# Rescheduling of the Fourier-half weight combinations and of the row-pair differences in the seven-product block multiply

A Trainium2 kernel in Tile, reviewed for correctness before it was run.

## The reference

~~~python
import jax, jax.numpy as jnp
from jax import lax
import numpy as np
D_MODEL = 1024
BATCH = 1
SEQ = 256
DEPTH = 1
DEC_BATCH = 1
DEC_SEQ = 2048
PAST_LEN = 128
GRID_W = 64
WIN_ROWS = 8
WIN_COLS = 16
NA_HEADS = 8
NA_HEAD_DIM = D_MODEL // 16
NA_WIDTH = NA_HEADS * NA_HEAD_DIM
F_GROUPS = 8
F_GROUP_DIM = D_MODEL // 16
F_WIDTH = F_GROUPS * F_GROUP_DIM
MIX_WIDTH = NA_WIDTH + F_WIDTH
IN_WIDTH = 4 * NA_WIDTH + 2 * F_WIDTH
Q_BLOCK_COLS = 16
N_COL_BLOCKS = GRID_W // Q_BLOCK_COLS
K_SLAB_COLS = 2 * Q_BLOCK_COLS
RMS_EPS = 1e-6
NEG_INF = -1e30
kernel_name = 'hybrid_na_fourier_encoder'
def rms_norm(x, g):
    xf = x.astype(jnp.float32)
    inv = lax.rsqrt(jnp.mean(xf * xf, axis=-1, keepdims=True) + RMS_EPS)
    return (xf * inv * g.astype(jnp.float32)).astype(x.dtype)
def _column_geometry():
    q_cols = np.arange(GRID_W).reshape(N_COL_BLOCKS, Q_BLOCK_COLS)
    win_start = np.clip(q_cols - WIN_COLS // 2, 0, GRID_W - WIN_COLS)
    slab_start = np.clip(np.arange(N_COL_BLOCKS) * Q_BLOCK_COLS - WIN_COLS // 2,
                         0, GRID_W - K_SLAB_COLS)
    slab_cols = slab_start[:, None] + np.arange(K_SLAB_COLS)[None, :]
    kc = slab_cols[:, None, :]
    valid = (kc >= win_start[:, :, None]) & (kc < win_start[:, :, None] + WIN_COLS)
    col_off = np.clip(kc - q_cols[:, :, None] + WIN_COLS - 1, 0, 2 * WIN_COLS - 2)
    return slab_cols, valid, col_off
def neighbourhood_attention(q, k, v, rpb):
    b, s, _ = q.shape
    rows = s // GRID_W
    kr = min(WIN_ROWS, rows)
    slab_cols, valid, col_off = _column_geometry()
    to_grid = lambda t: t.reshape(b, rows, GRID_W, NA_HEADS, NA_HEAD_DIM)
    qg, kg, vg = to_grid(q), to_grid(k), to_grid(v)
    bias_table = rpb.astype(jnp.float32)
    scale = NA_HEAD_DIM ** -0.5
    def one_row(r):
        rs = jnp.clip(r - kr // 2, 0, rows - kr)
        q_row = lax.dynamic_index_in_dim(qg, r, axis=1, keepdims=False)
        q_blk = q_row.reshape(b, N_COL_BLOCKS, Q_BLOCK_COLS, NA_HEADS, NA_HEAD_DIM)
        k_slab = lax.dynamic_slice_in_dim(kg, rs, kr, axis=1)[:, :, slab_cols]
        v_slab = lax.dynamic_slice_in_dim(vg, rs, kr, axis=1)[:, :, slab_cols]
        logits = jnp.einsum('bjqhd,bijkhd->bhjqik', q_blk, k_slab).astype(jnp.float32) * scale
        row_off = rs + jnp.arange(kr) - r + WIN_ROWS - 1
        bias = bias_table[:, row_off[None, None, :, None], col_off[:, :, None, :]]
        logits = jnp.where(valid[:, :, None, :], logits + bias, NEG_INF)
        shp = logits.shape
        p = jax.nn.softmax(logits.reshape(shp[:4] + (kr * K_SLAB_COLS,)), axis=-1).reshape(shp)
        out = jnp.einsum('bhjqik,bijkhd->bjqhd', p.astype(v.dtype), v_slab)
        return out.reshape(b, GRID_W, NA_WIDTH)
    out = lax.map(one_row, jnp.arange(rows))
    return jnp.swapaxes(out, 0, 1).reshape(b, s, NA_WIDTH)
def fourier_mix(u, w_f, b_f):
    b, s, _ = u.shape
    ug = u.astype(jnp.float32).reshape(b, s, F_GROUPS, F_GROUP_DIM)
    spec = jnp.fft.fft2(ug, axes=(1, 3), norm='ortho')
    mixed = spec.real.reshape(b, s, F_WIDTH).astype(u.dtype)
    return mixed @ w_f + b_f
def encoder_layer(x, w_in, rpb, w_fourier, b_fourier, g_pre, g_na, g_f, w_out, g_post):
    h = rms_norm(x, g_pre)
    proj = h @ w_in
    q, k, v, z_a, u_f, z_f = jnp.split(
        proj, [NA_WIDTH, 2 * NA_WIDTH, 3 * NA_WIDTH, 4 * NA_WIDTH, 4 * NA_WIDTH + F_WIDTH], axis=-1)
    y_a = neighbourhood_attention(q, k, v, rpb)
    y_f = fourier_mix(u_f, w_fourier, b_fourier)
    mixed = jnp.concatenate([rms_norm(y_a, g_na) * jax.nn.silu(z_a),
                             rms_norm(y_f, g_f) * jax.nn.silu(z_f)], axis=-1)
    out = mixed @ w_out
    return x + rms_norm(out, g_post)
def setup_inputs(seed: int = 0) -> dict:
    key = jax.random.key(seed)
    ks = jax.random.split(key, 12)
    f32 = jnp.float32
    nrm = lambda k, shp: jax.random.normal(k, shp, f32)
    return {
        'x_prompt': nrm(ks[0], (BATCH, SEQ, D_MODEL)),
        'x_sample': nrm(ks[1], (DEC_BATCH, DEC_SEQ, D_MODEL)),
        'w_in': nrm(ks[2], (DEPTH, D_MODEL, IN_WIDTH)) * D_MODEL ** -0.5,
        'rpb': nrm(ks[3], (DEPTH, NA_HEADS, 2 * WIN_ROWS - 1, 2 * WIN_COLS - 1)) * 0.5,
        'w_fourier': nrm(ks[4], (DEPTH, F_WIDTH, F_WIDTH)) * F_WIDTH ** -0.5,
        'b_fourier': nrm(ks[5], (DEPTH, F_WIDTH)) * 0.01,
        'g_pre': 1.0 + 0.1 * nrm(ks[6], (DEPTH, D_MODEL)),
        'g_na': 1.0 + 0.1 * nrm(ks[7], (DEPTH, NA_WIDTH)),
        'g_f': 1.0 + 0.1 * nrm(ks[8], (DEPTH, F_WIDTH)),
        'w_out': nrm(ks[9], (DEPTH, MIX_WIDTH, D_MODEL)) * MIX_WIDTH ** -0.5,
        'g_post': 1.0 + 0.1 * nrm(ks[10], (DEPTH, D_MODEL)),
    }
def reference(x_prompt, x_sample, w_in, rpb, w_fourier, b_fourier, g_pre, g_na, g_f, w_out, g_post):
    y_prompt = x_prompt
    y_sample = x_sample
    for l in range(DEPTH):
        y_prompt = encoder_layer(y_prompt, w_in[l], rpb[l], w_fourier[l], b_fourier[l],
                                 g_pre[l], g_na[l], g_f[l], w_out[l], g_post[l])
        y_sample = encoder_layer(y_sample, w_in[l], rpb[l], w_fourier[l], b_fourier[l],
                                 g_pre[l], g_na[l], g_f[l], w_out[l], g_post[l])
    return (y_prompt, y_sample)
_drawn_inputs = setup_inputs
def setup_inputs(seed=0):
    import zlib
    import numpy as np
    out = dict(_drawn_inputs(seed))
    spreads = {}
    factors = {'b_fourier': 7.811}
    for name, (base, spread) in spreads.items():
        noise = np.random.default_rng([zlib.crc32(name.encode()), seed]).standard_normal(out[name].shape)
        drawn = base * np.exp(spread * noise) if base else spread * noise
        out[name] = __import__('jax').numpy.asarray(drawn.astype(out[name].dtype))
    for name, factor in factors.items():
        out[name] = (out[name] * factor).astype(out[name].dtype)
    return out
~~~

## The kernel before

This version passed the check below.

Parts that the change does not touch are left out, as marked.

~~~python
from collections import deque
from contextlib import ExitStack
import numpy as np
import concourse.bacc as bacc
import concourse.bass as bass
import concourse.tile as tile
from concourse import mybir
from concourse.bass_utils import run_bass_kernel_spmd
F32 = mybir.dt.float32
F32R = mybir.dt.float32r
AF = mybir.ActivationFunctionType
ALU = mybir.AluOpType
PSUM = bass.MemoryType.PSUM
DRAM = bass.MemoryType.DRAM
TP, TS = 256, 2048
T = TP + TS
D = 1024
KC = 8
NA = 512
EPS = 1e-6
BIG = 1e30
NCOL = 1168
NG = 13
NK = 16
BP = (3, 5)
NR = (11, 15, 15, 12)
K0 = (0, 4, 12, 20)
KW = (23, 31, 31, 24)
KC0 = (0, 8, 24, 40)
YB = 2
NS = 2
PB = 2
WB = 2
SQ = 288
VB = 3
MAN = {mybir.EngineType.Activation, mybir.EngineType.DVE, mybir.EngineType.Pool, mybir.EngineType.SP}
# ... lines 37 to 146 left out
def pbc(ap, n=128):
    return bass.AP(tensor=ap.tensor, offset=ap.offset, ap=[[0, n]] + [list(d) for d in ap.ap[1:]])
def mm3(nc, out, lh, ll, rh, rl, first, last):
    nc.tensor.matmul(out, lh, rh, start=first, stop=False)
    nc.tensor.matmul(out, lh, rl, start=False, stop=False)
    nc.tensor.matmul(out, ll, rh, start=False, stop=last)
def mm3x(nc, out, lh, ll, rh, rl, first, last):
    nc.tensor.matmul(out, lh, rh, start=first, stop=False)
    nc.tensor.matmul(out, ll, rh, start=False, stop=False)
    nc.tensor.matmul(out, lh, rl, start=False, stop=last)
def build(tc, A, O):
# ... lines 158 to 160 left out
    cst = es.enter_context(tc.tile_pool(name="cst", bufs=1))
    dr = es.enter_context(tc.tile_pool(name="dr", bufs=1, space=DRAM))
    qD = dr.tile([4, 128, T], F32, name="qD")
    kD = dr.tile([4, 128, T], F32, name="kD")
    vD = [dr.tile([32, w, 512], F32, name="vD%d" % i) for i, w in enumerate(KW)]
    vP = dr.tile([2, 4, 40, 512], F32, name="vP")
    zD = dr.tile([2, 512, T], F32, name="zD")
    ZD = dr.tile([128, 16, 512], F32, name="ZD")
    uD = dr.tile([TP, 512], F32, name="uD")
    vN, uN = [dr.tile([2, 32, 32, 512], F32, name=n) for n in ("vN", "uN")]
    sD = dr.tile([5, 128, 4, 512], F32, name="sD")
    xD = dr.tile([7, 128, 4, 512], F32, name="xD")
    ivD = dr.tile([18, 128], F32, name="ivD")
    oD = dr.tile([T, D], F32, name="oD")
    yD = dr.tile([2, 4, 128, T], F32, name="yD")
    woD = dr.tile([2, 4, 128, D], F32, name="woD")
    tD = [dr.tile([4, 128, 2, 80 * n], F32, name="tD%d" % n) for n in (11, 15, 12)]
    ident = cst.tile([128, 128], F32, name="ident")
    ones = cst.tile([128, 1], F32, name="ones")
    nc.vector.memset(ones, 1.0)
    epst = cst.tile([128, 1], F32, name="epst")
    nc.vector.memset(epst, EPS)
    gpre = cst.tile([128, KC], F32, name="gpre")
    gmix = cst.tile([128, KC], F32, name="gmix")
    bfs = cst.tile([128, 4], F32, name="bfs")
    invt = cst.tile([128, 18], F32, name="invt")
    invf = cst.tile([128, 18], F32, name="invf")
    inva = cst.tile([128, 18], F32, name="inva")
    dnyq = cst.tile([128, 3], F32, name="dnyq")
    cm = cst.tile([128, 2, 40], F32, name="cm")
    pf = ExitStack()
    gp = es.enter_context(tc.tile_pool(name="gp", bufs=NG))
    ph = ExitStack()
    csp = pf.enter_context(tc.tile_pool(name="csp", bufs=1))
    cs2 = csp.tile([128, 2, 64], F32, name="cs2")
    hp = ph.enter_context(tc.tile_pool(name="hp", bufs=1))
    st = ph.enter_context(tc.tile_pool(name="st", bufs=2))
    ps = es.enter_context(tc.tile_pool(name="ps", bufs=3, space=PSUM))
    mmc = [0]
    def mmt(n):
        x = mmc[0] % 5 > 2
        mmc[0] += 1
        return ps.tile([128, n], F32, tag="t" if x else "a", name="mm", bufs=2 if x else 3)
    onesq = hp.tile([128, 128], F32, name="onesq")
    csm = hp.tile([128, 80], F32, name="csm")
    rmask = hp.tile([128, 48], F32, name="rmask")
    nc.gpsimd.memset(onesq, 1.0)
    idle = ps.tile([128, 512], F32, tag="c", name="idle", bufs=1)
    for x in range(10):
        nc.tensor.matmul(idle[:, :128], onesq, onesq, start=True, stop=True)
    def gt(shape, dtype, name):
        return gp.tile(shape, dtype, tag="g", name=name)
# ... lines 213 to 216 left out
    US = [128, 2, 512]
    BS = [128, KC, 128]
    W = {"v": [], "u": []}
    wt = []
    wn = [0]
    def k8(dtype, name, shape=(128, 4, 512)):
        return hp.tile(list(shape), dtype, tag="k8", name=name, bufs=NK)
# ... lines 224 to 228 left out
    def split_w(m, src, ks=range(2)):
        for k in ks:
# ... lines 231 to 236 left out
            W[m].append((h, l))
    def fold_u(raw, t):
        gj = raw.rearrange("p k (g j) -> p k g j", j=64)
        hgs = t.rearrange("p k (h g s) -> p k h g s", h=2, s=32)
# ... lines 241 to 244 left out
    PL = [(None, b) for b in range(2)] + [(s, b) for s in range(NS) for b in range(2)]
# ... lines 246 to 264 left out
    def row_scales(c0, n):
        t, y, s = [st.tile([128, 8], F32, tag="r" + x, name="r" + x, bufs=1)[:, :n] for x in "tys"]
# ... lines 267 to 274 left out
    def iv_rows(c0, n):
        ivr[c0] = ps.tile([128, 128], F32, tag="c", name="ivt", bufs=1)[:n]
        nc.tensor.transpose(ivr[c0], invt[:, c0:c0 + n], ident)
    def iv_put(c0, n):
        t = st.tile([8, 128], F32, tag="ivr", name="ivr", bufs=1)[:n]
        nc.scalar.copy(t, ivr.pop(c0))
        nc.sync.dma_start(ivD[c0:c0 + n], t)
    def iv_get(c0, n):
        t = ivb[c0] = st.tile([128, 512], F32, tag="e", name="iv", bufs=6) if n == 2 else \
            hp.tile([128, 1024], F32, tag="vw", name="iv", bufs=3)
        nc.sync.dma_start(t[:, :128 * n],
                          ivD[c0:c0 + n].rearrange("(o c) p -> o (c p)", o=1).to_broadcast([128, 128 * n]))
    def p_mm(m, c, kps, kks=None):
        if (m, c) not in acc:
            acc[m, c] = ps.tile([128, 512], F32, tag="b", name="mm", bufs=2) if (m, c) == ("u", 2) else mmt(512)
# ... lines 290 to 293 left out
    def vu_out(m, c):
        s, b = PL[c]
        o = st.tile([128, 512], F32, tag="f", name=m + "o", bufs=3)
# ... lines 297 to 310 left out
    VC = ((0, 0, 0, 23, 0), (1, 0, 8, 24, 0), (1, 1, 0, 7, 24), (2, 0, 24, 8, 0), (2, 1, 0, 23, 8), (3, 1, 8, 24, 0))
# ... lines 312 to 315 left out
    def u_load(n2):
        t = uu_[n2] = hp.tile([128, 2, 512], F32R, tag="vw", name="ut", bufs=3)
# ... lines 318 to 323 left out
    def u_stage1(n2):
        t = uu_.pop(n2)
        pz = ps.tile([128, 512], F32, tag="b", name="pz", bufs=2)
# ... lines 327 to 382 left out
    RV, RU = [], []
# ... lines 384 to 400 left out
    def op_split(j):
        r = op_[j][1]
        h = op_[j][0] = [gt(US, F32R, "vh"), hp.tile([128, 2, 512], F32R, tag="vw", name="vh", bufs=3)]
# ... lines 404 to 413 left out
    def et(name):
        return st.tile([128, 512], F32, tag="e", name=name, bufs=6)
    def vu(sg, S, hooks):
# ... lines 417 to 423 left out
        for i, (j, s) in enumerate(seq):
# ... lines 425 to 445 left out
            else:
                o = st.tile([128, 512], F32, tag="f", name="vuo", bufs=3)
# ... lines 448 to 454 left out
    ASRC = ((0, 0), (0, 1), 1, 0, (1, 0), (1, 1), (0, 1))
# ... lines 456 to 493 left out
    mt = []
    def t_load(x):
        mt.extend(k8(F32, "mt", (128, 2048)) for y in range(2))
        nc.sync.dma_start(mt[0][:, :1200], A["tr"][x])
# ... lines 498 to 517 left out
    warm = cst.tile([128, 1], F32, name="warm")
    f1 = st.tile([128, 128], F32, name="f1", bufs=1)
    f1h = st.tile([128, 128], F32R, name="f1h", bufs=1)
    f1l = st.tile([128, 128], F32R, name="f1l", bufs=1)
    ssq = st.tile([128, 32], F32, name="ssq", bufs=1)
# ... lines 523 to 527 left out
    x0 = [hp.tile([128, 776], F32, tag="vw", name="x0", bufs=3)]
    x0.append(hp.tile([128, 768], F32, tag="vw", name="x0", bufs=3))
# ... lines 530 to 662 left out
    for b in range(16):
# ... lines 664 to 691 left out
        o = st.tile([128, 256], F32, tag="f", name="f", bufs=3)
# ... lines 693 to 737 left out
    for i in range(16):
# ... lines 739 to 753 left out
        o = [st.tile([128, 1024], F32, tag="f", name="f", bufs=3) for x in range(2)]
        uu = {}
        def e_(name):
            uu[name] = st.tile([128, 512], F32, tag="e", name=name, bufs=6)
# ... lines 758 to 871 left out
    kp = es.enter_context(tc.tile_pool(name="kp", bufs=2, side="right"))
    tp = es.enter_context(tc.tile_pool(name="tp", bufs=1, side="right"))
    tp.tile([128, 8], F32, name="pad")
    jl = es.enter_context(tc.tile_pool(name="jl", bufs=3, side="right"))
    pq_ = ExitStack()
    sqp = pq_.enter_context(tc.tile_pool(name="sqp", bufs=1, side="right"))
    sqs = sqp.tile([128, T], F32, name="sqs")
    ab = pf.enter_context(tc.tile_pool(name="ab", bufs=1))
    ptb = [ps.tile([128, 512], F32, tag="t", name="ptb", bufs=2) for i in range(2)]
    pg = ExitStack()
    sm = pg.enter_context(tc.tile_pool(name="smF", bufs=1))
    nw = sm.tile([32, 512], F32, name="nw")
    nc.gpsimd.memset(nw, 0.0)
    f256 = sm.tile([128, 2, 258], F32, name="f256")
    nc.sync.dma_start(f256, A["f256"])
    up = sm.tile([128, 2, 512], F32, name="up")
    nc.sync.dma_start(up, uD.rearrange("(t p) c -> p t c", p=128))
    ABH, ABL = [ab.tile([128, 4, NCOL], F32R, name="ab" + x) for x in "hl"]
    a32 = ab.tile([96, NCOL], F32R, name="a32")
    w32 = ab.tile([96, 512], F32R, name="w32")
# ... lines 892 to 895 left out
    def split_32(view, src, pool=True, r=0):
# ... lines 897 to 901 left out
        else:
            nc.scalar.copy(view(a32[32:64]), src)
    def dft(p, c, pairs):
        cols = slice(256, 512, 8) if c == 4 else slice(c * 128, c * 128 + 128)
        for x, (z, d) in enumerate(pairs):
            nc.tensor.matmul(p, z[:, cols], d, start=x == 0, stop=x == len(pairs) - 1)
    zt = {}
    def z_mm(gq):
        for x in range(2):
# ... lines 911 to 915 left out
            zt[gq, x] = sm.tile([128, 512], F32, tag="zt", name="zt", bufs=4)
            (nc.scalar.copy if x and gq else nc.vector.tensor_copy)(zt[gq, x], ptb[x])
    def z_turn(gq):
        for j in range(2):
            p = ps.tile([128, 4, 128], F32, tag="a", name="pab")
# ... lines 921 to 925 left out
    def z_32(*qs):
        p = ps.tile([64, 4, 64], F32, tag="c", name="pab", bufs=1)
# ... lines 928 to 933 left out
    def z_nyq():
        p = ps.tile([128, 8], F32, tag="b", name="pny", bufs=2)
# ... lines 936 to 942 left out
    def z_pr():
        for m in range(3):
            p = ptb[m][:, :258].rearrange("p (c x) -> p c x", c=2) if m < 2 else \
                ps.tile([32, 4, 64], F32, tag="c", name="pup", bufs=1).rearrange("p a b -> p (a b)")[:, :129]
# ... lines 947 to 954 left out
    PQ = {}
    def pq(m):
        h, l = PQ[m] = gt([128, 2, 512], F32R, "pqh"), gt([128, 2, 512], F32R, "pql")
        for c in range(2):
            p = ps.tile([128, 512], F32, tag="b", name="ppq", bufs=2)
# ... lines 960 to 965 left out
            nq_ = sm.tile([128, 512], F32, name="nq", bufs=2)
            nc.scalar.copy(nq_, p)
            nc.gpsimd.dma_start(nw[16 * c:16 * c + 16:4], nq_[::32])
            nc.scalar.activation(h[:, c], p, AF.Copy, scale=dnyq[:, 2:3])
            nc.vector.scalar_tensor_tensor(out=l[:, c], in0=p, scalar=dnyq[:, 2:3], in1=f_(h[:, c]),
                                           op0=ALU.mult, op1=ALU.subtract)
# ... lines 972 to 989 left out
    KQ = T // 4
    def load_k(pr):
        kh = kp.tile([128, T], F32R, tag="kh", name="kh")
        kl = kp.tile([128, T], F32R, tag="kl", name="kl")
# ... lines 994 to 997 left out
    def split_k(kk, x, pool=False):
        ts = slice(x * KQ, (x + 1) * KQ)
        (nc.gpsimd.tensor_copy if pool else nc.scalar.copy)(kk[0][:, ts], kk[1][:, ts].bitcast(F32))
        nc.gpsimd.tensor_tensor(out=kk[1][:, ts], in0=kk[1][:, ts].bitcast(F32), in1=kk[0][:, ts].bitcast(F32),
                                op=ALU.subtract)
    TB = {}
    def load_t(pr, kind):
        t = TB[pr, kind] = tp.tile([128, 2400], F32, tag="tb", name="tb", bufs=2)
# ... lines 1006 to 1011 left out
    def mask_p(pr):
        v = TB[pr, 0][:, :640].rearrange("p (b x c) -> p b x c", b=2, c=40)
        nc.gpsimd.tensor_tensor(out=v, in0=cm.unsqueeze(2).to_broadcast([128, 2, 8, 40]), in1=v, op=ALU.subtract)
    def group(pr, i):
        if i == 0:
# ... lines 1017 to 1021 left out
    def prep(g):
        pr, ts = g["pr"], g["ts"]
        g["qh"] = jl.tile([128, 256], F32R, tag="qh", name="qh", bufs=4)
        g["ql"] = jl.tile([128, 256], F32R, tag="ql", name="ql", bufs=4)
# ... lines 1026 to 1032 left out
    def prep_v(g):
        cs = slice(g["pr"] * 128, g["pr"] * 128 + 128)
        g["v"] = jl.tile([128, 7, 128], F32, tag="v", name="v", bufs=VB)
        g["ch"], j = [], 0
        for b, (c0, w) in enumerate(g["t"]):
            n = g["nr"] * w
            if g["R"] is None:
# ... lines 1040 to 1045 left out
            f = n // z
            nc.sync.dma_start(g["v"][:z, j:j + f], src[:z * f, cs].rearrange("(j p) e -> p j e", p=z))
            if n % z:
                nc.sync.dma_start(g["v"][:n % z, j + f], src[z * f:, cs])
            ch = [(z * x, min(z, n - z * x), j + x) for x in range(m)]
            g["ch"].append(ch)
            j += len(ch)
        g["za"] = jl.tile([128, 256], F32, tag="za", name="za", bufs=VB)
        nc.sync.dma_start(g["za"], zD[1, cs, g["ts"]])
    def split_q(g):
        qh, ql = g["qh"], g["ql"]
        nc.scalar.copy(qh, ql.bitcast(F32))
        nc.gpsimd.tensor_tensor(out=ql, in0=ql.bitcast(F32), in1=qh.bitcast(F32), op=ALU.subtract)
    def sw(w):
        return w + w % 2
    def scores(g):
        nr = g["nr"]
        kk = [k.rearrange("p (r c) -> p r c", c=64) for k in KK[g["pr"]]]
        if "w" in g:
            sp = [ps.tile([128, 480], F32, tag="c", name="s", bufs=1), *ptb,
                  ps.tile([128, 480], F32, tag="a", name="s", bufs=3)]
        else:
            sp = [ps.tile([128, 480], F32, tag="b" if x == 3 else "a", name="s", bufs=2 if x == 3 else 3)
                  for x in range(4)]
        for b, (c0, w) in enumerate(g["t"]):
            for x in range(3):
                q = g["ql" if x == 2 else "qh"]
# ... lines 1073 to 1077 left out
        if "w" in g:
            return
        wide = [w == 31 or w == 40 and b for b, (c0, w) in enumerate(g["t"])]
        g["w"] = [jp.tile([128, 2, 480 if x else 360], F32, tag="ww" if x else "wn", name="w", bufs=WB) for x in wide]
        g["m"] = [jp.tile([128, 8], F32, tag="m", name="m", bufs=4) for b in range(2)]
    def rows(a, w):
        return a.rearrange("p (i x) -> p i x", x=w)
    def bias_max(g, b, h):
# ... lines 1086 to 1094 left out
        nc.vector.tensor_tensor_reduce(out=rows(g["w"][b][:, h, :n], w), in0=rows(g["s"][2 * b + h][:, :nr * sw(w)], sw(w))[:, :, :w], in1=tv,
                               scale=1.0, scalar=3.0e38, op0=ALU.add, op1=ALU.min, accum_out=g["m"][b][:, h:h + 1])
    def exps(g, b, h):
        w, m = g["w"][b][:, h, :g["nr"] * g["t"][b][1]], g["m"][b]
        nc.scalar.activation(w, w, AF.Exp, bias=m[:, h:h + 1], scale=-1.0, accum_out=m[:, 2 + h:3 + h])
    def soft(g, b):
        m = g["m"][b]
        nc.vector.reciprocal(m[:, 4:6], m[:, 2:4])
        for h in range(2):
            w = g["w"][b][:, h, :g["nr"] * g["t"][b][1]]
            nc.gpsimd.tensor_scalar(w, w, m[:, 4 + h:5 + h], 1.0, ALU.mult, ALU.mult)
    G = [group(pr, i) for pr in range(4) for i in range(9)]
    sc = load_k(0)
    KK = {0: load_k(0)}
# ... lines 1109 to 1117 left out
    load_t(0, 1)
    wo1 = [[gt([128, 2, 512], F32R, "wo1") for c in range(4)] for n in range(2)]
    prep(G[2])
    prep(G[3])
# ... lines 1122 to 1124 left out
    sm = pg.enter_context(tc.tile_pool(name="smY", bufs=2))
    sqy = pq_.enter_context(tc.tile_pool(name="sqy", bufs=1, side="right"))
    y0 = sqy.tile([128, 4, TP], F32, name="y0")
    for t, (g, x) in enumerate(zip(G, (0, 640))):
# ... lines 1129 to 1133 left out
        g["m"] = [sqy.tile([128, 8], F32, name="m%d%d" % (t, b)) for b in range(2)]
    wor1 = {}
    def wo1_load(c):
        wor1[c] = sm.tile([128, D], F32, tag="wr1", name="wr1", bufs=2)
        nc.sync.dma_start(wor1[c], A["wo"][1, c])
    def wo1_split(c):
        w, g = wor1.pop(c), gmix[:, 4 + c:5 + c]
        for n in range(2):
            o, i = wo1[n][c], w[:, n * 512:n * 512 + 512]
            nc.scalar.activation(o[:, 0], i, AF.Copy, scale=g)
            nc.vector.scalar_tensor_tensor(out=o[:, 1], in0=i, scalar=g, in1=f_(o[:, 0]), op0=ALU.mult,
                                           op1=ALU.subtract)
    for c in range(2):
        wo1_load(c)
    def y_mm(e, ti):
        n = 386 if ti == 2 else 384
        cs = slice(384 * ti, 384 * ti + n)
        p1 = ps.tile([128, 512], F32, tag="a", name="py1")
        p2 = ps.tile([128, 512], F32, tag="b", name="py2", bufs=2)
        es_ = slice(e * 128, e * 128 + 128)
        for m, p in ((0, p1), (1, p2)):
            for c in range(2):
                mm3(nc, p[:, :n], PQ[m][0][:, c, es_], PQ[m][1][:, c, es_],
                    ABH[:, 2 * m + c, cs], ABL[:, 2 * m + c, cs], c == 0, m == 1 and c == 1)
            if m == int(e == 0 and ti == 0):
                nc.tensor.matmul(p1[:, :n], w32[:, es_], a32[:, cs], start=False, stop=True)
        return p1, p2, n
    def y_out(e, ti, p1, p2, n, f=None):
        t1 = sm.tile([128, 386], F32, tag="t1", name="t1", bufs=3)
# ... lines 1163 to 1205 left out
    SY = 2 * SQ
    def square(i, n=SY):
# ... lines 1208 to 1211 left out
        sq = sm.tile([128, SY], F32, tag="sqf", name="sqf", bufs=2)[:, :n]
        nc.scalar.activation(sq, (Y1 if n == SY else Y)[:, ts], AF.Square)
        nc.gpsimd.tensor_tensor(out=sqs[:, ts], in0=sqs[:, ts], in1=sq, op=ALU.add)
    nc.sync.dma_start(y0, zD[0, :, :TP].rearrange("(c p) t -> p c t", p=128))
    for e in range(4):
        Y = sqy.tile([128, T], F32, tag="Y", name="Y", bufs=2)
        if e < 3:
            for x, ti in enumerate((2, 0, 1) if e else range(3)):
                y_out(e, ti, *y_mm(e, ti))
                if x == (1 if e else 2):
                    nc.gpsimd.tensor_tensor(out=y0[:, e], in0=Y[:, :TP], in1=y0[:, e], op=ALU.mult)
                for i in ((0,), (1, 2), (3,))[x] if e else ():
                    square(i)
                for c in {(0, 2): (0,), (1, 0): (1,), (1, 2): (2,), (2, 1): (3,)}.get((e, x), ()):
                    wo1_split(c)
                    if c == 0:
# ... lines 1228 to 1239 left out
        py = y_mm(e, 0)
        y0h = gt([128, 2, 4, 128], F32R, "y0h")
        y0h = [y0h[:, 0], y0h[:, 1]]
        nc.vector.tensor_tensor(out=y0[:, 3], in0=Y[:, :TP], in1=y0[:, 3], op=ALU.mult)
        sq = sm.tile([128, SY], F32, tag="sqf", name="sqf", bufs=2)
# ... lines 1245 to 1258 left out
    jp = pt.enter_context(tc.tile_pool(name="jp", bufs=2))
    sm = pt.enter_context(tc.tile_pool(name="smA", bufs=2))
    ysq = sm.tile([128, T], F32, name="ysq", bufs=1)
    V = nc.vector
    def rsq_ops(dst, ssum, n, scale):
        l, y, s, t = [sm.tile([128, 8], F32, tag="d" + x, name="d" + x, bufs=1)[:, :n] for x in "lyst"]
        nc.scalar.activation(l, ssum, AF.Ln, scale=scale, bias=epst)
        nc.scalar.activation(y, l, AF.Exp, scale=-0.5)
        V.tensor_scalar(s, ssum, -0.5 * scale, -0.5 * EPS, ALU.mult, ALU.add)
        def second():
            V.tensor_tensor(out=t, in0=y, in1=y, op=ALU.mult)
# ... lines 1270 to 1278 left out
    def ys_load(d, z=True):
        t, half = d["t"], d["half"]
        ts = slice(t * 128, t * 128 + 128)
        d["raw"] = sm.tile([128, 4, 128], F32, tag="yr", name="yr", bufs=3)
        nc.sync.dma_start(d["raw"], yD[half, :, :, ts].rearrange("c p t -> p c t"))
        if half and z:
            z_load(d)
    def z_load(d):
        ts = slice(d["t"] * 128, d["t"] * 128 + 128)
        d["z"] = sm.tile([128, 4, 128], F32, tag="yz", name="yz", bufs=1)
        nc.sync.dma_start(d["z"], zD[0, :, ts].rearrange("(c p) t -> p c t", p=128))
    def ys_mul(d):
        if d["half"]:
            nc.gpsimd.tensor_tensor(out=d["raw"], in0=d["raw"], in1=d["z"], op=ALU.mult)
    def y_parts(d):
        d["h"] = sm.tile([128, 4, 128], F32R, tag="yh", name="yh", bufs=3)
        d["l"] = sm.tile([128, 4, 128], F32R, tag="yl", name="yl", bufs=3)
    def y_hi(d):
        if "h" not in d:
            d["h"] = sm.tile([128, 4, 128], F32R, tag="yh", name="yh", bufs=3)
        nc.scalar.copy(d["h"], d["raw"])
    def y_lo(d):
        if "l" not in d:
            d["l"] = sm.tile([128, 4, 128], F32R, tag="yl", name="yl", bufs=3)
        V.tensor_tensor(out=d["l"], in0=d["raw"], in1=d["h"].bitcast(F32), op=ALU.subtract)
    def ys_split(d):
        y_hi(d)
# ... lines 1306 to 1310 left out
    def of_load(d):
        d["of"] = gt([128, D], F32, "of")
        nc.sync.dma_start(d["of"], oD[d["t"] * 128:d["t"] * 128 + 128, :])
    def xt_load(d):
        d["xt"] = qt([128, D], F32, "xt")
        nc.sync.dma_start(d["xt"], A["xn"][d["t"] * 128:d["t"] * 128 + 128, :])
    def f_mm(k, js=range(12)):
        d, n = ftiles[k // 2], k % 2
        if js[0] == 0:
            d["p"] = ps.tile([128, 512], F32, tag="b", name="po", bufs=2)
        out_mm(d, n, js, d["p"], lambda n, x, c: wo1[n][c][:, x])
    def a_mm(d, n, js=range(12)):
        if js[0] == 0:
            d["p", n] = ps.tile([128, 512], F32, tag="a" if n else "b", name="po", bufs=3 if n else 2)
        out_mm(d, n, js, d["p", n], lambda n, x, c: WO[c][x][:, n * 512:n * 512 + 512])
    def f_evac(k):
        d, n = ftiles[k // 2], k % 2
        t, p = d["t"], d.pop("p")
        if n == 0:
            d["o"] = gt([128, D], F32, "ofs")
        o = d["o"]
        ns = slice(n * 512, n * 512 + 512)
        if n:
            nc.scalar.activation(o[:, ns], p, AF.Copy, scale=invf[:, t:t + 1])
            nc.sync.dma_start(oD[t * 128:t * 128 + 128, :], o)
        else:
            V.tensor_scalar(o[:, ns], p, invf[:, t:t + 1], None, ALU.mult)
    def f_norm(ts):
        p = ps.tile([128, 18], F32, tag="c", name="pfn", bufs=1)
# ... lines 1340 to 1344 left out
    def norm_sums(sq, ts):
        n = 32 * len(ts)
        for x, t in enumerate(ts):
            nc.tensor.matmul(ptb[1][32 * x:32 * x + 32, :128], ones32, sq[:, t * 128:t * 128 + 128], start=True, stop=True)
        o = sm.tile([128, 128], F32, name="nsb", bufs=1)[:n]
        nc.scalar.copy(o, ptb[1][:n, :128])
        nsb.append(o)
    def norm_turn(dst, ts):
        o = nsb.pop()
        n = 32 * len(ts)
        p = ps.tile([128, 128], F32, tag="c", name="pn", bufs=1)[:, :n]
# ... lines 1356 to 1358 left out
    def a_norm(ds):
        p = ps.tile([128, 128], F32, tag="c", name="pna", bufs=1)
        for j, d in enumerate(ds):
            nc.tensor.matmul(p[:, j:j + 1], ysq[:, d["t"] * 128:d["t"] * 128 + 128], ones, start=True, stop=True)
        n = len(ds)
        rsq_ops(inva[:, ds[0]["i"]:ds[0]["i"] + n], p[:, :n], n, 1.0 / 512)
    def transp(g, b):
        ch = g["ch"][b]
        n, z = len(ch) * 128, ch[0][1]
        o = jp.tile([128, 2, 512], F32, tag="pt", name="pt", bufs=PB)
        for h in range(2):
            for j, (c0, nk, v) in enumerate(ch):
                nc.tensor.transpose(ptb[h][:nk, j * 128:j * 128 + 128], g["w"][b][:, h, c0:c0 + nk], ident)
            if h == 0:
                nc.scalar.copy(o[:z, h, :n], ptb[h][:z, :n])
            else:
                V.tensor_copy(o[:z, h, :n], ptb[h][:z, :n])
        g["pt"] = g.get("pt", []) + [o]
    yt = {}
    def pv(g):
        pr, R = g["pr"], g["R"]
        p = ps.tile([128, 2, 128], F32, tag="c", name="pv", bufs=1)
        for b, ch in enumerate(g["ch"]):
            for j, (c0, nk, v) in enumerate(ch):
                for h in range(2):
                    hs = slice(64 * h, 64 * h + 64)
# ... lines 1385 to 1395 left out
        if hc == 0:
            yt[0] = jp.tile([128, 512], F32, tag="y", name="y", bufs=YB)
# ... lines 1398 to 1401 left out
        else:
            sq = jp.tile([128, 256], F32, tag="sqa", name="sqa", bufs=2)
            s4 = sq.rearrange("p (b r c) -> p b r c", b=2, c=c)
            nc.scalar.activation(s4, p4, AF.Square)
            nc.gpsimd.tensor_tensor(out=view(ysq[:, ts]), in0=view(ysq[:, ts]), in1=s4, op=ALU.add)
        if R is None or hc:
            nc.sync.dma_start(yD[0, pr, :, ts], y)
    WO = [[None, None] for c in range(4)]
    WK = {24: (2, 0), 26: (2, 1), 28: (0, 0), 29: (0, 1), 30: (1, 0), 31: (1, 1), 33: (3, 0), 34: (3, 1)}
    NT = {4: range(2, 4), 6: range(4, 8), 7: range(8, 12), 8: range(12, 16), 9: range(16, 18),
          32: range(4), 34: range(4, 8), 36: range(8, 12)}
    TR, TT = {}, {}
    def qt(shape, dtype, name):
        return gq.tile(shape, dtype, tag="q", name=name)
    def t_load(j):
        for x in range(2):
            TR[j, x] = qt([128, D], F32, "wt")
            nc.sync.dma_start(TR[j, x], A["wo"][1, j + 2 * x])
    def t_parts(j):
        return [TR[j, x][:, n * 512:n * 512 + 512] for x in range(2) for n in range(2)], \
            [gmix[:, 4 + j + 2 * x:5 + j + 2 * x] for x in range(2)]
    def t_scale(j):
        (a1, a2, b1, b2), g = t_parts(j)
        nc.scalar.activation(a2, a2, AF.Copy, scale=g[0])
    def t_sum(j, i):
        (a1, a2, b1, b2), g = t_parts(j)
        o, x, y, op = ((a1, a1, a2, ALU.subtract), (a2, b2, a2, ALU.subtract), (b2, b2, a1, ALU.add),
                       (b1, b1, b2, ALU.subtract))[i]
        V.scalar_tensor_tensor(out=o, in0=x, scalar=g[i > 0], in1=y, op0=ALU.mult, op1=op)
    def t_hi(j, x, low):
        src = TR[j, x].rearrange("p (n e) -> p n e", n=2)
        h, l = TT[j, x] = qt([128, 2, 512], F32R, "th"), low([128, 2, 512], F32R, "tl")
        if x:
            nc.scalar.copy(h, src)
        else:
            nc.scalar.activation(h[:, 0], src[:, 0], AF.Copy, scale=-1.0)
            nc.scalar.copy(h[:, 1], src[:, 1])
    def t_lo(j, x):
        src = TR[j, x].rearrange("p (n e) -> p n e", n=2)
        h, l = TT[j, x]
# ... lines 1442 to 1444 left out
            V.scalar_tensor_tensor(out=l[:, 0], in0=src[:, 0], scalar=-1.0, in1=f_(h[:, 0]), op0=ALU.mult,
                                   op1=ALU.subtract)
            V.tensor_tensor(out=l[:, 1], in0=src[:, 1], in1=f_(h[:, 1]), op=ALU.subtract)
    TS = {9: ((t_load, 0), (t_load, 1)), 10: ((t_scale, 0), (t_scale, 1)), 11: ((t_sum, 0, 0), (t_sum, 0, 1)),
          12: ((t_hi, 0, 0, qt), (t_sum, 0, 2), (t_sum, 0, 3)), 13: ((t_lo, 0, 0), (t_hi, 0, 1, qt), (t_sum, 1, 0), (t_sum, 1, 1)),
          14: ((t_lo, 0, 1), (t_hi, 1, 0, gt), (t_sum, 1, 2)), 15: ((t_lo, 1, 0), (t_sum, 1, 3)),
          16: ((t_hi, 1, 1, gt), (t_lo, 1, 1))}
    def B_(name):
        n, x = {"11": (0, 0), "21": (0, 2), "22": (1, 2)}.get(name, (None, None))
        if n is not None:
            return [(wo1[n][x + c][:, 0], wo1[n][x + c][:, 1]) for c in range(2)]
        x, n = {"T1": (0, 0), "T3": (0, 1), "T4": (1, 0), "T2": (1, 1)}[name]
        return [(TT[c, x][0][:, n], TT[c, x][1][:, n]) for c in range(2)]
    def product(p, a, name, first):
        h, l = a
        for c, (bh, bl) in enumerate(B_(name)):
            for i, (y, b) in enumerate(((h, bh), (h, bl), (l, bh))):
                nc.tensor.matmul(p, y[:, c], b, start=first and c == i == 0, stop=c == 1 and i == 2,
                                 skip_group_check=not first)
    def part_hi(P, name, src, n):
        t = P[name] = [sm.tile([128, n, 128], F32R, tag="y%s%d" % (x, n) if n < 4 else "y" + x, name="y" + x,
                               bufs=3 if n == 4 else 1) for x in "hl"]
        nc.scalar.copy(t[0], src)
    def part_lo(P, name, src):
        h, l = P[name]
        V.tensor_tensor(out=l, in0=src, in1=f_(h), op=ALU.subtract)
    def half_of(t, x):
        return [y[:, 2 * x:2 * x + 2] for y in t]
    def p_sums(P, s):
        if s == -1:
            a, b = [d["raw"] for d in P["d"]]
            S = P["S"] = sm.tile([128, 6, 128], F32, tag="ysum", name="ysum", bufs=1)
            nc.gpsimd.tensor_tensor(out=S[:, 2:4], in0=b[:, :2], in1=b[:, 2:], op=ALU.add)
            nc.gpsimd.tensor_tensor(out=S[:, :2], in0=S[:, 2:4], in1=a[:, :2], op=ALU.subtract)
    def p_pre(P, s):
        d0, d1 = P["d"]
# ... lines 1481 to 1484 left out
    def p_hi(P, s):
        if s == -2:
            y_hi(P["d"][0])
        if s == 0:
            part_hi(P, "S3", P["d"][1]["raw"], 4)
            part_hi(P, "S4", P["S"][:, 4:], 2)
    def p_lo(P, s):
        if s < 0:
            d = P["d"][s + 2]
            V.tensor_tensor(out=d["raw"], in0=d["raw"], in1=d["z"], op=ALU.mult)
        if s == -2:
            z_load(P["d"][1])
        if s == -1:
            y_lo(P["d"][0])
        if s == 0:
            part_hi(P, "S21", P["S"][:, :4], 4)
            S, (a, b) = P["S"], [d["raw"] for d in P["d"]]
            V.tensor_tensor(out=b[:, :2], in0=a[:, :2], in1=b[:, :2], op=ALU.subtract)
            V.tensor_tensor(out=S[:, 4:], in0=a[:, 2:], in1=S[:, :2], op=ALU.subtract)
            part_lo(P, "S21", S[:, :4])
        if s == 1:
            part_lo(P, "S3", P["d"][1]["raw"])
            part_lo(P, "S4", P["S"][:, 4:])
    def p_mm(P, s, n):
        if n == 0:
            if s == 0:
                P["X"] = ps.tile([128, 512], F32, tag="b", name="px", bufs=2)
            a = half_of([P["d"][0][x] for x in "hl"], 0) if s == 0 else half_of(P[("S21", "S3", "S3")[s - 1]], s == 3)
            product(P["X"], a, ("11", "T2", "T3", "T4")[s], s == 0)
        elif s < 3:
            P["Z"] = ps.tile([128, 512], F32, tag="a", name="pz", bufs=3)
            a = (half_of([P["d"][0][x] for x in "hl"], 1), P["S21"] and half_of(P["S21"], 1), P["S4"])[s]
            product(P["Z"], a, ("21", "T1", "22")[s], True)
    def p_evac(P, s, n):
        (t0, t1), lo, hi = [d["t"] for d in P["d"]], slice(0, 512), slice(512, 1024)
        s0, s1 = invf[:, t0:t0 + 1], invf[:, t1:t1 + 1]
        p = P["XZ"[n]]
        def copy(o, s):
            nc.scalar.activation(o, p, AF.Copy, scale=s)
        def add(o, s):
            V.scalar_tensor_tensor(out=o, in0=p, scalar=s, in1=o, op0=ALU.mult, op1=ALU.add)
        def store(o, t):
            nc.sync.dma_start(oD[t * 128:t * 128 + 128, :], o)
        if (s, n) == (0, 0):
            P["o"] = [gt([128, D], F32, "ofs"), None]
        o0, o1 = P["o"]
        if n == 0:
# ... lines 1532 to 1538 left out
        elif s < 3:
            add(o0[:, hi if s else lo], s0)
            if s == 1:
                o1 = P["o"][1] = gt([128, D], F32, "ofs")
                copy(o1[:, hi], s1)
            if s == 2:
                store(o0, t0)
    P0 = 16
    LATE = 14
    PAIRS = [{"d": ftiles[t:t + 2], "k": 2 * t, "S21": None, "S4": None} for t in range(P0 // 2, 18, 2)]
    def pairs(k, f, lo, hi, *a):
        for P in PAIRS:
            if lo <= k - P["k"] <= hi:
                f(P, k - P["k"], *a)
    YSQ = {2: [(Y2, 256, 512), (Y2, 512, 1024)], 3: [(Y, 256, 512), (Y2, 1024, 1664)], 4: [(Y2, 1664, 2304)],
           5: [(Y, 512, 1110)], 6: [(Y, 1110, 1708)], 7: [(Y, 1708, 2304)]}
    ftiles[0]["h"], ftiles[0]["l"] = y0h
    y_parts(ftiles[1])
    ftiles[1]["raw"] = y0[:, :, 128:]
    kl1 = kp.tile([128, T], F32R, tag="kl", name="kl")
    for x in range(2):
# ... lines 1560 to 1577 left out
    ones32 = sm.tile([128, 32], F32, name="ones32", bufs=1)
    nc.vector.memset(ones32, 1.0)
    for k in range(2, len(G) + 1):
        pr, i = divmod(k, 9)
        g, f = G[k] if k < len(G) else None, G[k - 1] if k else None
        if pr < 3:
            if i == 3:
                KK[pr + 1] = load_k(pr + 1) if pr else (kp.tile([128, T], F32R, tag="kh", name="kh"), kl1)
# ... lines 1586 to 1593 left out
        if k == 34:
            gpb = gt([128, D], F32, "gpb")
            nc.sync.dma_start(gpb, pbc(A["gpost"]))
        if k == 28:
            for c, x in enumerate(("kh", "kl")):
                w = kp.tile([128, T], F32R, tag=x, name="wk")
                WO[c] = [w[:, 56 + D * y:56 + D * y + D] for y in range(2)]
        if k in WK:
            c, y = WK[k]
            if c > 1:
                WO[c][y] = (qt if (c, y) == (2, 0) else gt)([128, D], F32R, "wk")
            nc.sync.dma_start(WO[c][y].bitcast(F32), woD[y, c])
        x = k // 2 + 1
        if g:
            scores(g)
            if 2 < k < P0 - 2 and k % 2 == 0:
                ys_mul(ftiles[x])
                if k < P0 - 4:
                    ys_load(ftiles[x + 1])
            pairs(k, p_pre, -4, 0)
            bias_max(g, 0, 0)
            exps(g, 0, 0)
# ... lines 1616 to 1621 left out
        if g:
# ... lines 1623 to 1627 left out
            if k < P0:
                f_mm(k, range(6))
            pairs(k, p_mm, 0, 3, 0)
            pairs(k, p_lo, -2, 1)
            soft(g, 0)
            pairs(k, p_sums, -1, -1)
            exps(g, 1, 1)
        else:
            a_mm(atiles[0], 0, range(6, 12))
        if k in NT:
            norm_turn(invf if k < 32 else inva, NT[k])
        if f:
            transp(f, 1)
        pairs(k, p_evac, 0, 3, 0)
        if g:
            if k + 2 < len(G):
                split_q(G[k + 2])
# ... lines 1645 to 1650 left out
        run_later()
        for v, x0, x1 in YSQ.get(k, []):
            nc.scalar.activation(v[:, x0:x1], v[:, x0:x1], AF.Square)
            V.tensor_tensor(out=sqs[:, x0:x1], in0=sqs[:, x0:x1], in1=v[:, x0:x1], op=ALU.add)
        for t, *a in TS.get(k, ()):
            t(*a)
        if g and k < P0:
            f_mm(k, range(6, 12))
        elif g:
            pairs(k, p_mm, 0, 3, 1)
        else:
            a_mm(atiles[0], 1, range(6))
        if k % 2 and k < P0 - 1:
            ys_split(ftiles[x])
        pairs(k, p_evac, 0, 2, 1)
        pairs(k, p_hi, -2, 0)
        if pr < 3 and i in (5, 6, 7, 8):
            split_k(KK[pr + 1], i - 5)
# ... lines 1669 to 1678 left out
        if k == 8:
            pq_.close()
            gq = pt.enter_context(tc.tile_pool(name="gq", bufs=7, side="right"))
# ... lines 1682 to 1693 left out
    def evac(d, p, ns, q):
# ... lines 1695 to 1697 left out
        jk = jp.tile([128, 512], F32, tag="y", name="jk", bufs=YB)
        nc.scalar.activation(jk[:, :ns.stop - ns.start], of[:, ns], AF.Square, accum_out=sa[:, q:q + 1])
    def a_evac(d, n):
        if n == 0:
            d["sa"] = sm.tile([128, 6], F32, tag="sa", name="sa")
# ... lines 1703 to 1706 left out
    def guess(d, q=1):
        sa = d["sa"]
        r = d["r"] = sm.tile([128, 4], F32, tag="sr", name="sr")
        nc.scalar.activation(r[:, 3:4], sa[:, q:q + 1], AF.Ln, scale=1.0 / D, bias=sa[:, 2:3])
        nc.scalar.activation(r[:, 1:2], r[:, 3:4], AF.Exp, scale=-0.5)
    def factor(d, q=1):
        sa, r = d["sa"], d["r"]
# ... lines 1714 to 1717 left out
    def residual(d, n, ns=None):
# ... lines 1719 to 1723 left out
        else:
            V.scalar_tensor_tensor(out=of[:, ns], in0=ptb[n], scalar=s, in1=of[:, ns], op0=ALU.mult, op1=ALU.mult)
            nc.gpsimd.tensor_tensor(out=xt[:, ns], in0=of[:, ns], in1=xt[:, ns], op=ALU.add)
        nc.sync.dma_start(O["yo"][d["t"] * 128:d["t"] * 128 + 128, ns], xt[:, ns])
    def last_tile(d, b):
        og = d["og"] = gt([128, D], F32, "og")
        nc.gpsimd.tensor_tensor(out=og[:, :512], in0=d["of"][:, :512], in1=gpb[:, :512], op=ALU.mult)
        for q, ns in enumerate((slice(512, 896), slice(896, 1024))):
            p = ps.tile([128, 384], F32, tag="a", name="pl", bufs=3)[:, :ns.stop - ns.start]
# ... lines 1733 to 1746 left out
        for ns in (slice(0, 512), slice(512, 768), slice(768, 1024)):
            residual(d, 0, ns)
    for j, d in enumerate(atiles):
        if j + 3 < 18:
            ys_load(atiles[j + 3])
# ... lines 1752 to 1782 left out
def kernel(**inputs):
    arrays = {**layout({k: np.asarray(v) for k, v in inputs.items()}), **constants()}
    nc = bacc.Bacc("TRN2", target_bir_lowering=False, num_devices=1, dynamic_dma_scratch_size=1024)
    A = {k: nc.dram_tensor(k, v.shape, mybir.dt.from_np(v.dtype), kind="ExternalInput").ap()
         for k, v in arrays.items()}
    O = {"yo": nc.dram_tensor("yo", (T, D), F32, kind="ExternalOutput").ap()}
# ... lines 1789 to 1791 left out
    y = np.asarray(r.results[0]["yo"])
    return y[:TP].reshape(1, TP, D), y[TP:].reshape(1, TS, D)
~~~

## The change

The change takes Vector work off the critical steps of the attention loop while the combined weights T1 to T4 are prepared. A second Scalar scaling of `b2` lets two of the four weight combinations run on GpSimd as plain tensor ops. The Vector and GpSimd steps move into a new table `TM`, issued right after the last transposes of a step, while Scalar steps and loads stay in `TS`. The two row differences that feed S3 and S4 move out of `p_lo` into `p_dif`, issued at the same new point.

~~~diff
--- before.py
+++ after.py
@@ -1422,13 +1422,17 @@
             [gmix[:, 4 + j + 2 * x:5 + j + 2 * x] for x in range(2)]
     def t_scale(j):
         (a1, a2, b1, b2), g = t_parts(j)
         nc.scalar.activation(a2, a2, AF.Copy, scale=g[0])
+        nc.scalar.activation(b2, b2, AF.Copy, scale=g[1])
     def t_sum(j, i):
         (a1, a2, b1, b2), g = t_parts(j)
         o, x, y, op = ((a1, a1, a2, ALU.subtract), (a2, b2, a2, ALU.subtract), (b2, b2, a1, ALU.add),
                        (b1, b1, b2, ALU.subtract))[i]
-        V.scalar_tensor_tensor(out=o, in0=x, scalar=g[i > 0], in1=y, op0=ALU.mult, op1=op)
+        if i in (1, 2):
+            nc.gpsimd.tensor_tensor(out=o, in0=x, in1=y, op=op)
+        else:
+            V.scalar_tensor_tensor(out=o, in0=x, scalar=g[i > 0], in1=y, op0=ALU.mult, op1=op)
     def t_hi(j, x, low):
         src = TR[j, x].rearrange("p (n e) -> p n e", n=2)
         h, l = TT[j, x] = qt([128, 2, 512], F32R, "th"), low([128, 2, 512], F32R, "tl")
         if x:
@@ -1444,21 +1448,23 @@
         else:
             V.scalar_tensor_tensor(out=l[:, 0], in0=src[:, 0], scalar=-1.0, in1=f_(h[:, 0]), op0=ALU.mult,
                                    op1=ALU.subtract)
             V.tensor_tensor(out=l[:, 1], in0=src[:, 1], in1=f_(h[:, 1]), op=ALU.subtract)
-    TS = {9: ((t_load, 0), (t_load, 1)), 10: ((t_scale, 0), (t_scale, 1)), 11: ((t_sum, 0, 0), (t_sum, 0, 1)),
-          12: ((t_hi, 0, 0, qt), (t_sum, 0, 2), (t_sum, 0, 3)), 13: ((t_lo, 0, 0), (t_hi, 0, 1, qt), (t_sum, 1, 0), (t_sum, 1, 1)),
-          14: ((t_lo, 0, 1), (t_hi, 1, 0, gt), (t_sum, 1, 2)), 15: ((t_lo, 1, 0), (t_sum, 1, 3)),
-          16: ((t_hi, 1, 1, gt), (t_lo, 1, 1))}
+    TS = {9: ((t_load, 0), (t_load, 1)), 10: ((t_scale, 0),), 11: ((t_scale, 1),),
+          12: ((t_hi, 0, 0, qt), (t_hi, 0, 1, gt)), 13: ((t_hi, 1, 0, gt),), 14: ((t_hi, 1, 1, qt),)}
+    TM = {11: ((t_sum, 0, 0), (t_sum, 1, 0), (t_sum, 0, 1), (t_sum, 0, 2)),
+          12: ((t_sum, 0, 3), (t_sum, 1, 1), (t_sum, 1, 2)), 13: ((t_lo, 0, 0), (t_sum, 1, 3)),
+          14: ((t_lo, 0, 1), (t_lo, 1, 0)), 15: ((t_lo, 1, 1),)}
     def B_(name):
         n, x = {"11": (0, 0), "21": (0, 2), "22": (1, 2)}.get(name, (None, None))
         if n is not None:
             return [(wo1[n][x + c][:, 0], wo1[n][x + c][:, 1]) for c in range(2)]
         x, n = {"T1": (0, 0), "T3": (0, 1), "T4": (1, 0), "T2": (1, 1)}[name]
         return [(TT[c, x][0][:, n], TT[c, x][1][:, n]) for c in range(2)]
-    def product(p, a, name, first):
+    def product(p, a, name, first, cs=range(2)):
         h, l = a
-        for c, (bh, bl) in enumerate(B_(name)):
+        for c in cs:
+            bh, bl = B_(name)[c]
             for i, (y, b) in enumerate(((h, bh), (h, bl), (l, bh))):
                 nc.tensor.matmul(p, y[:, c], b, start=first and c == i == 0, stop=c == 1 and i == 2,
                                  skip_group_check=not first)
     def part_hi(P, name, src, n):
@@ -1487,8 +1493,12 @@
             y_hi(P["d"][0])
         if s == 0:
             part_hi(P, "S3", P["d"][1]["raw"], 4)
             part_hi(P, "S4", P["S"][:, 4:], 2)
+    def p_dif(P, s):
+        S, (a, b) = P["S"], [d["raw"] for d in P["d"]]
+        V.tensor_tensor(out=b[:, :2], in0=a[:, :2], in1=b[:, :2], op=ALU.subtract)
+        V.tensor_tensor(out=S[:, 4:], in0=a[:, 2:], in1=S[:, :2], op=ALU.subtract)
     def p_lo(P, s):
         if s < 0:
             d = P["d"][s + 2]
             V.tensor_tensor(out=d["raw"], in0=d["raw"], in1=d["z"], op=ALU.mult)
@@ -1497,12 +1507,9 @@
         if s == -1:
             y_lo(P["d"][0])
         if s == 0:
             part_hi(P, "S21", P["S"][:, :4], 4)
-            S, (a, b) = P["S"], [d["raw"] for d in P["d"]]
-            V.tensor_tensor(out=b[:, :2], in0=a[:, :2], in1=b[:, :2], op=ALU.subtract)
-            V.tensor_tensor(out=S[:, 4:], in0=a[:, 2:], in1=S[:, :2], op=ALU.subtract)
-            part_lo(P, "S21", S[:, :4])
+            part_lo(P, "S21", P["S"][:, :4])
         if s == 1:
             part_lo(P, "S3", P["d"][1]["raw"])
             part_lo(P, "S4", P["S"][:, 4:])
     def p_mm(P, s, n):
@@ -1637,8 +1644,11 @@
         if k in NT:
             norm_turn(invf if k < 32 else inva, NT[k])
         if f:
             transp(f, 1)
+        for t, *a in TM.get(k, ()):
+            t(*a)
+        pairs(k, p_dif, 0, 0)
         pairs(k, p_evac, 0, 3, 0)
         if g:
             if k + 2 < len(G):
                 split_q(G[k + 2])
~~~

## The check

The check is the build for the chip, then a run in the instruction-level simulator with its race detector on. The run must end, and the outputs must be finite and agree with the reference within bounds. The ways it can end:

A. it passes
B. a data race: two accesses to the same memory (SBUF, PSUM or DRAM) that nothing orders, a PSUM bank conflict among them
C. a semaphore race: a wait that different increments can meet, or an increment or clear that is not ordered with a wait and can change what the wait sees
D. deadlock or hang: instructions wait on each other for ever, whether the build finds the cycle, the simulator stops, or the run times out
E. NaN or inf turns up in an output or on the way
F. wrong values: finite, but they differ from the reference by more than the check allows
G. a read of memory that was never written or still holds another tile's data, or an access out of bounds
H. the build refuses the kernel: no space, an operand or instruction that the hardware rules do not allow, or a check of the builder such as low-precision accumulation
I. the chip stops the program with an error

## The review, before the run

**Algebra of the combinations.** With `a2` and `b2` already scaled, the four sums should give:
- a1 = B11 − B12
- a2 = B22 − B12
- b2 = B22 + B11 − B12
- b1 = B21 − b2

Branch 0 keeps `scalar=g[0]` on a1 and branch 3 keeps `g[1]` on b1. Branches 1 and 2 lose their scalar because `t_scale` now multiplies `b2` by `g[1]`. This is right only if `t_scale(j)` is issued before every `t_sum(j, ...)`.

**Order of the two tables, the place that deserves the least trust.** Inside one step k, `for t, *a in TM.get(k, ())` stands right after `transp(f, 1)`. `for t, *a in TS.get(k, ())` stands later, after `run_later()` and the `YSQ` loop. So TM of step k is traced before TS of step k.

- j=0: `t_scale(0)` is in TS 10 and its sums are in TM 11 and 12. Good.
- j=1: `t_scale(1)` is in TS 11, but `(t_sum, 1, 0)` is in TM 11, so the sum comes first.

Tile keeps the traced order, so `t_sum(1, 0)` reads `a2` as loaded and the scaling waits behind that read. There is no race; the wrong value is simply well ordered. The result is a1 = g·W11 − W12 with W12 unscaled. `(t_sum, 1, 1)` in TM 12 sees the scaled `a2`, so T3 is right and T1 is not.

**Does the error cancel?** Let e = (1 − g)·W12 for this 128-row chunk. T1 gains e and T2 loses e. The stored T4, B21 − T2, gains e.
- C11 is P1 + P2 and is untouched.
- C12 and C22 gain (S1 − S2)e = A11·e.
- C21 gains −S2·e + A22·e = (A11 − A21)e.

None of these is zero. `g_f` is 1 + 0.1·normal, so e is about 10% of the weights of one chunk in eight. That is about 0.1·sqrt(1/8) ≈ 3.5% of the projection's rms in C12 and C22, and more in C21. It reaches every pair from tile 8 to tile 17. After the post norm that is a few hundredths against outputs of order one. A kernel that spends three F32R products on each matmul is built for a far tighter bound.

**Other TM/TS orders.**
- `t_sum(0,3)` in TM 12 precedes `t_hi(0,0)` and `t_hi(0,1)` in TS 12.
- `t_sum(1,2)` in TM 12 and `t_sum(1,3)` in TM 13 precede `t_hi(1,1)` in TS 14.
- Every `t_lo` is at least one step after its `t_hi`, and the last is TM 15. T2 and T1 are first used at k=17.

**Slots of `gq` (7).**
- Four TR tiles plus th00, tl00 and th01 make 7.
- `t_lo(0,0)` frees one and th10 takes it.
- `t_lo(0,1)` and `t_lo(1,0)` free two, and th11 and tl11 take them.
- `t_lo(1,1)` leaves 6, as before.

Two lows still go to `gp`, only a step or two earlier. Eight `wo1` tiles and two lows leave three of 13 slots for `ofs`. No deadlock is seen.

**`p_dif`.** It runs at s=0 after `p_lo` has split S21, and before `p_hi` reads `d[1]["raw"]` and `S[:, 4:]` at the end of the step. `S[:, :2]` is unchanged when read by `part_lo`. Pairs start four steps apart, so the single `ysum` buffer is past its last read at s=1 before the next pair's s=−1 write.

**`product`.** `cs` defaults to both chunks, and the start and stop flags are unchanged. PSUM tiles and banks are unchanged.

**GpSimd ops.** Operands are F32 in SBUF with equal [128, 512] shapes. In-place output matches its input exactly. Nothing touches PSUM. Tile supplies the waits between GpSimd, Vector and Scalar.

**Non-finite values and unwritten reads.** All operands are loaded before use and the error is bounded, so outputs stay finite.

Chances: A 5%, B 1%, C 0.5%, D 2%, E 0.5%, F 89%, G 1%, H 0.7%, I 0.3%.

Forecast: F.

## The result

The version gave wrong values.

~~~text
output 0 (1, 256, 1024): relative error 1.331e-06 (under 2e-2 is asked for); farthest at (0, 77, 311): -0.5190503597259521 for -0.5190626382827759
output 1 (1, 2048, 1024): relative error 2.009e-02 (under 2e-2 is asked for); farthest at (0, 1754, 109): -1.062572956085205 for -0.6767098307609558
~~~

## Why

**The fault is the issue order of two steps that work on chunk j=1.** The change gives the scaling its own place with `11: ((t_scale, 1),)` in `TS`. It puts the first sum of the same chunk in the new table with `TM = {11: ((t_sum, 0, 0), (t_sum, 1, 0), ...`.

In one trip of the loop, `for t, *a in TM.get(k, ())` stands after `transp(f, 1)`. `for t, *a in TS.get(k, ())` stands later, after `run_later()` and the `YSQ` loop. So at k=11 `t_sum(1, 0)` is issued before `t_scale(1)`. It computes a1 = g·W11 − W12 with `a2` as loaded, where B12 = g·W12 was meant. The scaling then waits behind that read, as the code order says, so there is no race to report.

Before the change, `t_scale(1)` ran at k=10 and `t_sum(1, 0)` at k=13.

**How it spreads.** Let e = (1 − g)·W12.
- T1 is the negated a1 and gains e.
- `t_sum(1, 2)` adds a1 into `b2`, so T2 loses e.
- `t_sum(1, 3)` subtracts `b2`, so T4 gains e.
- T3 comes from `t_sum(1, 1)`, issued at k=12 after the scaling, and is right.

Carried through the seven products, C11 is unharmed, C12 and C22 gain A11·e, and C21 gains (A11 − A21)·e.

**The size fits the message.** `g_f` deviates from 1 by about 0.1, and one chunk of the eight in the output projection is hit. The error variance, relative to the projection, is 0.01/8 = 0.00125 in C12 and C22, about 0.0025 in C21 and 0 in C11. The mean is 0.00125. `PAIRS` covers `ftiles` 8 to 17, ten of the 16 sample tiles if the list is in token order, which leaves 0.00078. The output is x plus the normalised projection, with variance near 2. The ratio is 0.00039 and its root 0.0198. The tool printed 2.009e-02, if its figure is a ratio of norms.

**The place fits too.** Sample token 1754 is row 2010 of `T`, in tile 15, the second of its pair if the list is in token order. Column 109 is in the low half, so it is C21, the worst block. Output 0 is tiles 0 and 1, which take the plain `f_mm` path and never use T1 to T4; hence 1.331e-06.

**Repair.** None is shown. The smallest is to scale chunk 1 one step earlier, at k=10 together with chunk 0, as before the change (not run):

~~~python
TS = {9: ((t_load, 0), (t_load, 1)), 10: ((t_scale, 0), (t_scale, 1)),
~~~

The entry for 11 is then dropped. Both chunks are loaded at k=9, and the scaling is in place, so no slot changes. By reading, this restores the intended sums. Moving `(t_sum, 1, 0)` to the head of `TM[12]` would do the same (not run).

The second `activation` in `t_scale`, the GpSimd branch in `t_sum`, `p_dif` and the `cs` argument of `product` were read and found to play no part.

**Not settled.** No run isolates the parts of the change. A smaller second error beneath this one is not excluded, and the largest single difference, about 0.39, was not rebuilt from the inputs.

## On a chip

A chip would be expected to compute with the same wrong weights and report no error, because the misplaced read is well ordered and the wrong operand is ordinary finite data. This rests on the code; no run on a chip is shown.

## The review in hindsight

The review named the cause and the letter. The deciding step was comparing the two loops inside one trip: "So TM of step k is traced before TS of step k", followed by checking each j against both tables. Reading only step numbers, where both entries say 11, would not have shown it.

One step was weak: "A kernel that spends three F32R products on each matmul is built for a far tighter bound." That was a guess from the style of the code. The bound is 2e-2, and the version missed it by less than half a percent of the bound.

The review had the block errors (none in C11, A11·e twice, (A11 − A21)·e once) and the tile range, but stopped at "a few hundredths". Averaging over the four blocks and ten of the 16 sample tiles, and adding the residual x, gives about 0.02. That would have shown that the verdict hung on the unseen bound, and that 89% for F leaned on an unsupported premise. The mechanism was certain; the outcome was close.

## What to carry to other kernels

When scheduled steps are split over two tables, compare not only the step numbers but the order in which one trip walks the tables; equal keys hide a producer placed after its consumer. Where the waits follow the order of the code, as here, such a fault raises no race: the accesses are ordered, but the wrong way round. When predicting wrong values, carry the error to the whole output, with the share of tiles and the residual, before comparing it with a bound: here a plain logic error came out at 2.009e-02 against 2e-2.
